# A change to a kernel

A Trainium2 kernel in Tile for eight cores. Each change is traced through the code before it is run; then its result is given, and at the end why.

## The inputs

From the reference program:

~~~python
D_MODEL = 1024
BATCH = 1
SEQ = 1024
DEPTH = 1
CHUNK = 64
Q_BLOCK = 128
N_HEADS = 8
HEAD_DIM = 128
D_ATT = N_HEADS * HEAD_DIM
D_RNN = D_MODEL
N_RNN_BLOCKS = 8
RNN_BLOCK = D_RNN // N_RNN_BLOCKS
CONV_WIDTH = 4
RG_C = 8.0
D_FF = -(-8 * D_MODEL // (3 * 256)) * 256
D_PLE = 256
DN_ALPHA = float((2 * DEPTH) ** 0.25)
DN_BETA = float((8 * DEPTH) ** -0.25)
LN_EPS = 1e-5
COLS = [D_ATT, D_ATT, D_ATT, N_HEADS, D_RNN, D_RNN, D_MODEL, D_MODEL]
N_IN = sum(COLS)
SPLITS = list(np.cumsum(COLS)[:-1].tolist())
kernel_name = "hybrid_fox_rglru_deepnorm_encoder"
_first_inputs = setup_float32
~~~

The reference program's inputs, by name, type and shape, before any split over the cores:

~~~text
x: bfloat16 [1, 1024, 1024]
p: bfloat16 [1, 1, 1024, 256]
ln_in_g: bfloat16 [1024]
ln_in_b: bfloat16 [1024]
w_in: bfloat16 [1, 1024, 7176]
b_forget: bfloat16 [1, 8]
conv_w: bfloat16 [1, 4, 1024]
conv_b: bfloat16 [1, 1024]
rg_w_a: bfloat16 [1, 8, 128, 128]
rg_b_a: bfloat16 [1, 1024]
rg_w_x: bfloat16 [1, 8, 128, 128]
rg_b_x: bfloat16 [1, 1024]
rg_lambda: bfloat16 [1, 1024]
w_branch_att: bfloat16 [1, 1024, 1024]
w_branch_rnn: bfloat16 [1, 1024, 1024]
b_merge: bfloat16 [1, 2, 1024]
w_out: bfloat16 [1, 1024, 1024]
ln_mix_g: bfloat16 [1, 1024]
ln_mix_b: bfloat16 [1, 1024]
w_ffn_in: bfloat16 [1, 1024, 5632]
w_ffn_out: bfloat16 [1, 2816, 1024]
ln_ffn_g: bfloat16 [1, 1024]
ln_ffn_b: bfloat16 [1, 1024]
w_ple: bfloat16 [1, 256, 1024]
w_ple_gate: bfloat16 [1, 1024, 1024]
b_ple_gate: bfloat16 [1, 1024]
ln_ple_g: bfloat16 [1, 1024]
ln_ple_b: bfloat16 [1, 1024]
~~~

## The kernel

This version passes the check below. Parts that the changes do not touch are left out, as marked.

~~~python
import math
from concourse import mybir
import concourse.bass as bass
from concourse.libnrt import PhysicalAddress, get_dma_mask_from_physical, logical_to_physical_core_id
from concourse.masks import make_identity
BF = mybir.dt.bfloat16
F32 = mybir.dt.float32
ACT = mybir.ActivationFunctionType
ALU = mybir.AluOpType
AX = mybir.AxisListType
ALPHA = float(2 ** 0.25)
EPS = 1e-5
SCALE = 1.0 / math.sqrt(128.0)
NEG = -1.0e30
ORD = {mybir.EngineType.PE, mybir.EngineType.Activation, mybir.EngineType.DVE, mybir.EngineType.SP}
MESH = ("core_a", "core_b", "hbm")
def input_shard_spec():
    return {
        "x": (None, MESH, None),
        "p": (None, None, MESH, None),
        "b_forget": (None, MESH),
        "conv_w": (None, None, MESH),
# ... lines 23 to 31 left out
def _target(arm, r):
    base = arm.logical - arm.logical % 8
    phys = logical_to_physical_core_id(base + r, arm.pa.node_id)
    return (PhysicalAddress.from_phys(phys, node_id=arm.pa.node_id),
            get_dma_mask_from_physical(arm.pa.phys, phys))
def _mask_to(arm, src, dst):
    base = arm.logical - arm.logical % 8
    a, b = (logical_to_physical_core_id(base + r, arm.pa.node_id) for r in (src, dst))
    return get_dma_mask_from_physical(a, b)
def kernel(tc, ins, outs):
    nc = tc.nc
    out = outs[0]
    ins = {k: v[tuple(slice(None) for _ in v.shape)] for k, v in ins.items()}
    x = ins["x"]
    G = [list(range(8))]
    POOL = mybir.EngineType.Pool
    with tc.sbuf_pool(name="sb", bufs=1) as sb, tc.psum_pool(name="ps", bufs=1) as ps, tc.sbuf_pool(name="ov", bufs=1) as ov:
        def T(shape, dt, name, **kw):
            return sb.tile(shape, dt, name=name, **kw)
        def bank(dt=F32):
            return ps.tile([128, 512 if dt == F32 else 1024], dt, name="bk", tag="bk", bufs=8)
        def two():
            return [bank(), bank()]
        sm = bank
        H2 = (slice(0, 512), slice(512, 1024))
        def w2():
            return T([128, 1024], BF, "w2", tag="w2", bufs=14)
        def w16():
            return T([128, 8, 1024], BF, "w16", tag="w16", bufs=3)
        def half_bf():
            return T([128, 512], BF, "hb16", tag="hb16", bufs=14)
        def half_f():
            return T([128, 512], F32, "hf32", tag="hf32", bufs=5)
        def f32buf(i):
            return ov.tile([128, 1024], F32, name="fb%d" % i, offset=4096 * i)
        pid = nc.sync.partition_id()
        hid_ = pid % 2
        SYNC = mybir.DependencyInfo(mybir.DependencyClass.Sync, mybir.DependencyReason.DATA)
        def after(inst, earlier):
            tc.add_manual_dep(inst.ins, earlier.ins.name, SYNC, reason="pace loads")
        loads = []
        gate = []
        def ld(o, src, depth=3, **kw):
            i = nc.sync.dma_start(out=o, in_=src, **kw)
            if len(loads) >= depth:
                after(i, loads[-depth])
            for g in gate:
                after(i, g)
            gate.clear()
            loads.append(i)
        xr = w2()
# ... lines 83 to 96 left out
        def load_slice(nm, off):
            w = w2()[:].rearrange("p (k c) -> p k c", c=128)
            ld(w, w_in[:, :, bass.ds(pid * 128 + off, 128)])
            wst[nm] = w
# ... lines 101 to 106 left out
        def load_w16(src, k0, k1):
            w = w16()
            v = src.rearrange("(k p) n -> p k n", p=128)
            for k in range(k0, k1):
                ld(w[:, k - k0, :], v[:, k, :])
            return w
        fsrc = ins["w_ffn_in"][0].rearrange("(k p) n -> p k n", p=128)
        w_fi = []
        def load_fi(k):
            if k < 5:
                w = T([128, 2, 1408], BF, "w_fi%d" % k)
            else:
                w = ov.tile([128, 2, 1408], BF, name="w_fi%d" % k, offset=5632 * (k - 5))
            for g in range(2):
                ld(w[:, g, :], fsrc[:, k, bass.ds(hid_ * 1408 + 2816 * g, 1408)])
            w_fi.append(w)
        ident = T([128, 128], BF, "ident")
        make_identity(nc, ident[:])
        trif = T([128, 128], F32, "trif")
        nc.gpsimd.memset(trif[:], 1.0)
        nc.gpsimd.affine_select(out=trif[:], in_=trif[:], compare_op=ALU.is_ge, fill=0.0, base=0,
                                pattern=[[1, 128]], channel_multiplier=-1)
        mskq = T([128, 128], BF, "mskq")
        nc.gpsimd.memset(mskq[:], 0.0)
        nc.gpsimd.affine_select(out=mskq[:], in_=mskq[:], compare_op=ALU.is_ge, fill=NEG, base=0,
                                pattern=[[-1, 128]], channel_multiplier=1)
        mskk = T([128, 128], BF, "mskk")
        nc.gpsimd.memset(mskk[:], 0.0)
        nc.gpsimd.affine_select(out=mskk[:], in_=mskk[:], compare_op=ALU.is_ge, fill=NEG, base=0,
                                pattern=[[1, 128]], channel_multiplier=-1)
        tiny = T([128, 1], F32, "tiny")
        nc.vector.memset(tiny[:], 1.0e-37)
        lnh = T([128, 1], F32, "lnh")
        nc.vector.memset(lnh[:], math.log(0.5))
        mhalf = T([128, 1], F32, "mhalf")
        nc.gpsimd.memset(mhalf[:], -0.5)
        cmean = T([128, 2], BF, "cmean")
        nc.vector.memset(cmean[:, 0:1], 1.0 / 1024)
        nc.vector.memset(cmean[:, 1:2], -1.0 / 1024)
        epst = T([1, 1], F32, "epst")
        nc.vector.memset(epst[:], EPS / (ALPHA * ALPHA))
        ones = T([128, 128], BF, "ones")
        nc.vector.memset(ones[:], 1.0)
        onesf = T([128, 128], F32, "onesf")
        nc.vector.memset(onesf[:], 1.0)
        identf = T([64, 64], F32, "identf")
        nc.vector.tensor_copy(out=identf[:], in_=ident[0:64, 0:64])
        sel = T([16, 8], BF, "sel")
        nc.vector.tensor_tensor(out=sel[:], in0=ident[0:16, 0:8], in1=ident[0:16, 8:16], op=ALU.add)
        U = T([128, 8192], BF, "U")
        d_all = [U[:, 4096 * h:4096 * h + 4096].rearrange("p (r f) -> p r f", r=8) for h in range(2)]
        hA = U[:, 0:4096].rearrange("p (r f) -> p r f", r=8)
        hB = U[:, 4096:8192].rearrange("p (r f) -> p r f", r=8)
        rcv = [T([128, 8, 128], BF, "rcv%d" % i) for i in range(4)]
        vc = T([128, 16], F32, "vc")
        vcb = T([128, 10], F32, "vcb")
        vcc = T([128, 32], F32, "vcc")
        def columns(dst, v, n):
            vt = sm(BF)
            nc.tensor.transpose(vt[:, 0:n], v[:], ident[0:n, 0:n])
            return nc.vector.tensor_copy(out=dst[:], in_=vt[:, 0:n])
        columns(vc, vecA, 16)
        def row_stats(y, eps, name, p=slice(0, 128)):
            st = T([128, 2, 6], F32, name + "st")
            for c in range(2):
                nc.vector.bn_stats(out=st[p, c, :], in_=y[c])
            mv = T([128, 2], F32, name + "mv")
            nc.vector.bn_aggr(out=mv[p, :], in_=st[p, :, :].rearrange("p a b -> p (a b)"))
            ve = T([128, 1], F32, name + "ve")
            nc.vector.tensor_scalar(out=ve[p, :], in0=mv[p, 1:2], scalar1=eps, scalar2=None, op0=ALU.add)
            rs = T([128, 1], F32, name + "rs")
            nc.gpsimd.tensor_tensor(out=rs[p, :], in0=ve[p, :], in1=mhalf[p, :], op=ALU.pow)
            return mv, rs
        warm_src = T([128, 512], BF, "warm_src")
        nc.vector.memset(warm_src[:], 0.0)
        def warm(n):
            t = bank()
            for _ in range(n):
                nc.tensor.matmul(t[:], ident[:], warm_src[:], start=True, stop=True)
        def ln_transposed(n, vc, vg, vb, dst, sp=5):
            ta, tb = sm(BF), sm(BF)
            for k in range(8):
                t = ta if k < sp else tb
                o = (k if k < sp else k - sp) * 128
                nc.tensor.transpose(t[:, o:o + 128], n[:, k * 128:(k + 1) * 128], ident[:])
            for k in range(8):
                t = ta if k < sp else tb
                o = (k if k < sp else k - sp) * 128
                if k >= sp:
                    nc.scalar.activation(out=dst[:, k, :], in_=t[:, o:o + 128], func=ACT.Identity,
                                         bias=vc[:, vb + k:vb + k + 1], scale=vc[:, vg + k:vg + k + 1])
                else:
                    last = nc.vector.tensor_scalar(out=dst[:, k, :], in0=t[:, o:o + 128],
                                                   scalar1=vc[:, vg + k:vg + k + 1],
                                                   scalar2=vc[:, vb + k:vb + k + 1], op0=ALU.mult, op1=ALU.add)
            return last
        with tc.collective(replica_groups=G,
                           shared_outs=[U[:]] + [r[:] for r in rcv], sems=8) as cc, tc.manual_schedule(engines=ORD):
            mv0, rs0 = row_stats([xr[:, 0:512], xr[:, 512:1024]], EPS, "l0")
            n0 = w2()
            for c in range(2):
                nc.vector.tensor_scalar(out=n0[:, H2[c]], in0=xr[:, H2[c]], scalar1=mv0[:, 0:1], scalar2=rs0[:],
                                        op0=ALU.subtract, op1=ALU.mult)
            warm(2)
            h0T = T([128, 8, 128], BF, "h0T")
            lastev = ln_transposed(n0, vc, 0, 8, h0T, sp=4)
            after(columns(vcb, vecB, 10), lastev)
            warm(8)
            for i, h in enumerate((hA, hB)):
                cc.remote_dma_broadcast_einops(h, h0T[:, 4 * i:4 * i + 4, :].rearrange("p k s -> p (k s)"),
                                               remote_sem=cc.sems[i], repeat="R p f -> S p R f")
            gate.append(lastev)
            gate.append(cc.last_trigger)
            ld(wvf[:, :, 0:128], w_in[:, :, bass.ds(pid * 128 + 2048, 128)])
            ld(wvf[:, :, 128:129], w_in[:, :, bass.ds(pid + 3072, 1)], allow_slow_non_contiguous=True)
            load_slice("k", 1024)
            rgw = T([128, 2, 128], BF, "rgw")
            ld(rgw[:, 0, :], ins["rg_w_a"][0, 0])
            ld(rgw[:, 1, :], ins["rg_w_x"][0, 0])
            for nm, off in (("ry", 4104), ("ga", 5128), ("gb", 6152)):
                load_slice(nm, off)
# ... lines 228 to 234 left out
            for k in range(5):
                load_fi(k)
            cc.wait_inc(cc.sems[0], 16, acquire=[hA])
            cc.wait_inc(cc.sems[1], 16, acquire=[hB])
            def hs(k, blk):
                return (hA if k < 4 else hB)[:, blk, (k % 4) * 128:(k % 4 + 1) * 128]
            def hmov(k, half):
                return (hA if k < 4 else hB)[:, 4 * half:4 * half + 4, (k % 4) * 128:(k % 4 + 1) * 128]
# ... lines 243 to 255 left out
            def proj_mm(t, nm, half, k):
                nc.tensor.matmul(t[:], wst[nm][:, k, :], hmov(k, half), start=(k == 0), stop=(k == 7))
            def proj(nm):
                t = two()
                for half in range(2):
                    for k in range(8):
                        proj_mm(t[half], nm, half, k)
                return t
            fq = []
            def queue(nm):
                t = [None, None]
                for half in range(2):
                    for k in range(8):
                        fq.append((nm, t, half, k))
                return t
            def fill(n):
                for _ in range(min(n, len(fq))):
                    nm, t, half, k = fq.pop(0)
                    if k == 0:
                        t[half] = bank()
                    proj_mm(t[half], nm, half, k)
# ... lines 277 to 295 left out
            V = T([128, 8, 129], BF, "V")
# ... lines 297 to 374 left out
            def score_max(i):
                L = (i + 1) * 128
                for c in range(0, L, 512):
                    e = min(L, c + 512)
                    n = e - c
                    t = bank()
                    nc.tensor.matmul(t[:, 0:n], qT[:, i * 128:(i + 1) * 128], kT[:, c:e], start=True, stop=e < L)
                    if e == L:
                        nc.tensor.matmul(t[:, n - 128:n], ident[:], mskq[:], start=False, stop=True)
                    nc.vector.tensor_tensor_reduce(out=t[:, 0:n], in0=t[:, 0:n], in1=ncb[:, c:e], scale=1.0,
                                                   scalar=mpos[:, i:i + 1] if c else -3.0e38, op0=ALU.add, op1=ALU.max,
                                                   accum_out=mpos[:, i:i + 1])
            def max_split(half):
                ii = slice(4 * half, 4 * half + 4)
                nc.vector.tensor_scalar(out=mhl[:, ii, 0], in0=mpos[:, ii], scalar1=-1.0, scalar2=None, op0=ALU.mult)
                nc.vector.scalar_tensor_tensor(out=mhl[:, ii, 1], in0=mpos[:, ii], scalar=-1.0, in1=mhl[:, ii, 0],
                                               op0=ALU.mult, op1=ALU.subtract)
            def max_rows(half):
                tp = sm(BF)
                for i in range(4):
                    nc.tensor.transpose(tp[0:2, i * 128:(i + 1) * 128], mhl[:, 4 * half + i, :], ident[:])
                nc.vector.tensor_copy(out=mT[:, half * 512:(half + 1) * 512], in_=tp[0:2, 0:512])
            probs = {}
            def score_exp(half, j):
                q0 = max(j * 128, half * 512)
                n = (half + 1) * 512 - q0
                s = sm()
                pT = half_bf()
                nc.tensor.matmul(s[:, 0:n], kT[:, j * 128:(j + 1) * 128], qT[:, q0:q0 + n], start=True, stop=False)
                if j >= 4 * half:
                    nc.tensor.matmul(s[:, 0:128], ident[:], mskk[:], start=False, stop=False)
                nc.tensor.matmul(s[:, 0:n], ones[0:2, :], mT[:, q0:q0 + n], start=False, stop=True)
                nc.scalar.activation(out=pT[:, 0:n], in_=s[:, 0:n], func=ACT.Exp, bias=negc[:, j:j + 1], scale=SCALE)
                probs[half, j] = (pT, q0)
            def weigh(half):
                acc = two()
                for b in range(4):
                    qb = 4 * half + b
                    o = (b % 2) * 129
                    for j in range(qb + 1):
                        pT, q0 = probs[half, j]
                        nc.tensor.matmul(acc[b // 2][:, o:o + 129], pT[:, qb * 128 - q0:qb * 128 - q0 + 128], V[:, j, :],
                                         start=(j == 0), stop=(j == qb))
                return acc
            def normalise(acc):
                accv = [t[:, 0:258].rearrange("p (b c) -> p b c", c=129) for t in acc]
                rec = T([128, 2, 2], F32, "rec", bufs=2)
                an = half_bf()
                for h in range(2):
                    nc.vector.reciprocal(out=rec[:, h, :], in_=accv[h][:, :, 128])
                    nc.vector.tensor_tensor(out=an[:, h * 256:(h + 1) * 256].rearrange("p (b c) -> p b c", c=128),
                                            in0=accv[h][:, :, 0:128],
                                            in1=rec[:, h, :].rearrange("p (b o) -> p b o", o=1).broadcast_to([128, 2, 128]),
                                            op=ALU.mult)
                return an
            def flip(an, half):
                at = sm(BF)
                for b in range(4):
                    nc.tensor.transpose(at[:, b * 128:(b + 1) * 128], an[:, b * 128:(b + 1) * 128], ident[:])
                nc.vector.tensor_copy(out=att[:, half * 512:(half + 1) * 512], in_=at[:, 0:512])
            def a2a(i, src):
                cc.remote_dma_broadcast_einops(rcv[i][:], src[:].rearrange("p (b s) -> p b s", s=128),
                                               remote_sem=cc.sems[3 if i == 3 else 2], rearrange="R p S f -> S p R f")
            ry = queue("ry")
            ga = queue("ga")
            gb = queue("gb")
            for i in range(4):
                score_max(i)
            max_split(0)
            fill(4)
            score_max(4)
            score_max(5)
# ... lines 447 to 454 left out
            max_split(1)
            nc.vector.scalar_tensor_tensor(out=th[:], in0=a2[:], scalar=1.0, in1=th[:], op0=ALU.add, op1=ALU.mult)
            acc0 = weigh(0)
            fill(2)
# ... lines 459 to 476 left out
            hst = th
            nc.vector.tensor_tensor_scan(out=hst[:], data0=av[:], data1=ti[:], initial=0.0, op0=ALU.mult, op1=ALU.add)
            gl = w2()
            fill(14)
            for h in range(2):
                nc.scalar.activation(out=gl[:, H2[h]], in_=ry[h][:], func=ACT.Gelu_apprx_tanh)
            nc.vector.tensor_tensor(out=gl[:], in0=hst[:], in1=gl[:], op=ALU.mult)
            a2a(2, gl)
            fill(48)
            for i, t in enumerate((ga, gb)):
                g = w2()
                for h in range(2):
                    nc.scalar.activation(out=g[:, H2[h]], in_=t[h][:], func=ACT.Tanh, bias=hb[:, 2 + i:3 + i],
                                         scale=0.5)
                nc.vector.tensor_scalar(out=g[:], in0=g[:], scalar1=1.0, scalar2=0.5 / ALPHA, op0=ALU.add,
                                        op1=ALU.mult)
                a2a(i, g)
            for k in range(5, 8):
                load_fi(k)
            cc.wait_inc(cc.sems[3], 16, acquire=[rcv[3][:]])
            cc.wait_inc(cc.sems[2], 48, acquire=[r[:] for r in rcv[0:3]])
            w_ple = []
            for k in range(2):
                w = w2()
                ld(w[:], ins["w_ple"][0, k * 128:(k + 1) * 128, :])
                w_ple.append(w)
            prT = sm(BF)
            for k in range(2):
                nc.tensor.transpose(prT[:, k * 128:(k + 1) * 128], pr[:, k * 128:(k + 1) * 128], ident[:])
            pTs = T([128, 2, 128], BF, "pTs")
            nc.vector.tensor_scalar(out=pTs[:].rearrange("p k s -> p (k s)"), in0=prT[:, 0:256], scalar1=0.5 / ALPHA,
                                    scalar2=None, op0=ALU.mult)
            mT_ = w2()[:].rearrange("p (m s) -> p m s", s=128)
            columns(vcc, vecC, 32)
            wide = []
            for i in range(4):
                w = T([128, 8, 64], BF, "wide%d" % i)
                nc.vector.tensor_copy(out=w[:], in_=vcc[:, 8 * i:8 * i + 8].rearrange(
                    "p (k o) -> p k o", o=1).broadcast_to([128, 8, 64]))
                wide.append(w[:].rearrange("p k s -> p (k s)"))
            RS = (slice(0, 64), slice(64, 128))
            EPS2 = EPS / (ALPHA * ALPHA)
            def run(g, ns=None):
                left = ns
                for cost in g:
                    if left is not None:
                        left -= cost
                        if left <= 0:
                            return
            def run_all(g):
                for _ in g:
                    pass
            def chain(*gs):
                for g in gs:
                    yield from g
            m1 = [half_bf() for _ in range(2)]
            def branch(h, w, i, post):
                for c in range(2):
                    t = bank()
                    for m in range(4):
                        mm = 4 * c + m
                        for k in range(8):
                            nc.tensor.matmul(t[:, m * 64:(m + 1) * 64], w[:, k, mm * 128:(mm + 1) * 128],
                                             rcv[i][:, k, RS[h]], start=(k == 0), stop=(k == 7))
                            yield 33
                    post(h, c, t)
            def gated(i, c, h):
                return rcv[i][:, 4 * c:4 * c + 4, RS[h]]
            merged = [half_bf() for _ in range(2)]
            def q256(t, c):
                return t[:, c * 256:(c + 1) * 256]
            def as3(ap):
                return ap.rearrange("p (m s) -> p m s", s=64)
            def post_a(h, c, t):
                nc.vector.tensor_tensor(out=as3(q256(m1[h], c)), in0=as3(t[:, 0:256]), in1=gated(0, c, h), op=ALU.mult)
            def post_b(h, c, t):
                m2 = half_bf()
                nc.vector.tensor_tensor(out=as3(m2[:, 0:256]), in0=as3(t[:, 0:256]), in1=gated(1, c, h), op=ALU.mult)
                nc.vector.tensor_tensor(out=q256(merged[h], c), in0=q256(m1[h], c), in1=m2[:, 0:256], op=ALU.add)
            def project(h, banks):
                for c in range(2):
                    t = bank()
                    banks.append(t)
                    for m in range(4):
                        mm = 4 * c + m
                        for k in range(8):
                            nc.tensor.matmul(t[:, m * 64:(m + 1) * 64], w_o[:, k, mm * 128:(mm + 1) * 128],
                                             merged[h][:, k * 64:(k + 1) * 64], start=(k == 0), stop=(k == 7))
                            yield 33
            def norm_columns(banks, res, g, b, dst, filler, name, fills=(1100, 900, 700)):
                y, sq = half_bf(), half_bf()
                for c in range(2):
                    nc.vector.tensor_tensor(out=as3(q256(y, c)), in0=as3(banks[c][:, 0:256]),
                                            in1=res[:, 4 * c:4 * c + 4, :], op=ALU.add)
                    nc.scalar.activation(out=q256(sq, c), in_=q256(y, c), func=ACT.Square)
                run(filler, fills[0])
                st = bank()
                for k in range(8):
                    nc.tensor.matmul(st[0:64, 0:2], y[:, k * 64:(k + 1) * 64], cmean[:], start=(k == 0), stop=(k == 7))
                nc.tensor.matmul(st[0:64, 2:3], onesf[0:1, 0:64], epst[:], start=True, stop=False)
                for k in range(8):
                    nc.tensor.matmul(st[0:64, 2:3], sq[:, k * 64:(k + 1) * 64], cmean[:, 0:1], start=False,
                                     stop=(k == 7))
                sc = T([64, 4], F32, name + "sc")
                dgs = T([64, 2, 64], F32, name + "dgs")
                nc.vector.tensor_copy(out=sc[:, 0:2], in_=st[0:64, 0:2])
                nc.vector.scalar_tensor_tensor(out=sc[:, 2:3], in0=sc[:, 0:1], scalar=sc[:, 1:2], in1=st[0:64, 2:3],
                                               op0=ALU.mult, op1=ALU.add)
                nc.gpsimd.tensor_tensor(out=sc[:, 3:4], in0=sc[:, 2:3], in1=mhalf[0:64, :], op=ALU.pow)
                nc.vector.tensor_scalar(out=dgs[:, 0, :], in0=identf[:], scalar1=sc[:, 1:2], scalar2=None, op0=ALU.mult)
                run(filler, fills[1])
                nc.tensor.matmul(st[:, 64:128], onesf[0:64, :], dgs[:, 0, :], start=True, stop=True)
                def spread(t, n):
                    return t.rearrange("p (o s) -> p o s", o=1).broadcast_to([128, n, 64])
                yc, t = half_bf(), half_bf()
                for c in range(2):
                    nc.vector.tensor_tensor(out=as3(q256(yc, c)), in0=as3(q256(y, c)), in1=spread(st[:, 64:128], 4),
                                            op=ALU.add)
                    if c == 0:
                        nc.vector.tensor_scalar(out=dgs[:, 1, :], in0=identf[:], scalar1=sc[:, 3:4], scalar2=None,
                                                op0=ALU.mult)
                nc.vector.tensor_tensor(out=yc[:], in0=yc[:], in1=g, op=ALU.mult)
                run(filler, fills[2])
                br = bank()
                nc.tensor.matmul(br[:, 0:64], onesf[0:64, :], dgs[:, 1, :], start=True, stop=True)
                nc.vector.tensor_tensor(out=as3(t[:]), in0=as3(yc[:]), in1=spread(br[:, 0:64], 8), op=ALU.mult)
                nc.vector.tensor_tensor(out=dst, in0=as3(t[:]), in1=as3(b), op=ALU.add)
            def swap(src, dst, sem):
                for arm in tc.SwitchCoreId([POOL]):
                    to, m = _target(arm, (arm.logical % 8) ^ 1)
                    cc.remote_dma_fused([bass.RemoteDMATransfer(dma_engine_mask=m, srcs=[src], dsts=[
                        bass.Dst(dst, rid=to.rid, pnc=to.pnc, write_sem=sem.sem)])])
                cc.wait_inc(sem, 16, acquire=[dst])
            h1T = [T([128, 8, 64], BF, "h1T%d" % h) for h in range(2)]
            h1pv = [U[:, 4096 * h:4096 * h + 512].rearrange("p (k s) -> p k s", k=8) for h in range(2)]
            fpp = [rcv[3][:].rearrange("p k s -> p (k s)")[:, H2[h]] for h in range(2)]
            pleT = T([128, 8, 128], BF, "pleT")
            def embed():
                for c in range(2):
                    t = bank()
                    for m in range(4):
                        for k in range(2):
                            nc.tensor.matmul(t[:, m * 128:(m + 1) * 128],
                                             w_ple[k][:, (4 * c + m) * 128:(4 * c + m + 1) * 128], pTs[:, k, :],
                                             start=(k == 0), stop=(k == 1))
                            yield 60
                    nc.scalar.copy(out=pleT[:, 4 * c:4 * c + 4, :], in_=t[:].rearrange("p (m s) -> p m s", s=128))
            run(branch(0, w_ba, 3, post_a))
# ... lines 625 to 627 left out
            run(project(0, y1[0]))
            fl1 = chain(branch(1, w_br, 2, post_b), embed(), project(1, y1[1]))
            norm_columns(y1[0], h0T[:, :, RS[0]], wide[0], wide[1], h1T[0][:], fl1, "a0")
            swap(h1T[0][:], h1pv[0], cc.sems[4])
            run(fl1)
            w_fo = load_w16(ins["w_ffn_out"][0], 0, 8)
            w_fo2 = []
            for f in range(8, 11):
                w = w2()
                ld(w[:], ins["w_ffn_out"][0, f * 128:(f + 1) * 128, :])
                w_fo2.append(w)
            w_pg = load_w16(ins["w_ple_gate"][0], 0, 8)
            bpg = w2()
            ld(bpg[0:1, :], ins["b_ple_gate"])
            pgr, pbr = half_bf(), half_bf()
            for t, nm in ((pgr, "ln_ple_g"), (pbr, "ln_ple_b")):
                for c in range(2):
                    ld(t[RS[c], :], ins[nm][:, H2[c]].broadcast_to([64, 512]))
            def fo(f):
                return w_fo[:, f, :] if f < 8 else w_fo2[f - 8]
            def hidden(hT, out):
                for f0, nf in ((0, 8), (8, 3)):
                    g, u = bank(), bank()
                    for w, t in ((0, g), (1, u)):
                        for f in range(nf):
                            for k in range(8):
                                nc.tensor.matmul(t[:, f * 64:(f + 1) * 64],
                                                 w_fi[k][:, w, (f0 + f) * 128:(f0 + f + 1) * 128], hT[:, k, :],
                                                 start=(k == 0), stop=(k == 7))
                                yield 33
                    n = nf * 64
                    tt, sg, hd = half_bf(), half_f(), half_bf()
                    nc.scalar.activation(out=tt[:, 0:n], in_=g[:, 0:n], func=ACT.Tanh, scale=0.5)
                    nc.vector.scalar_tensor_tensor(out=sg[:, 0:n], in0=tt[:, 0:n], scalar=1.0, in1=g[:, 0:n],
                                                   op0=ALU.add, op1=ALU.mult)
                    nc.vector.scalar_tensor_tensor(out=hd[:, 0:n], in0=sg[:, 0:n], scalar=0.5 / ALPHA, in1=u[:, 0:n],
                                                   op0=ALU.mult, op1=ALU.mult)
                    out.append(hd)
            def contract(hid, banks):
                for c in range(2):
                    t = bank()
                    banks.append(t)
                    for m in range(4):
                        mm = 4 * c + m
                        for f in range(11):
                            nc.tensor.matmul(t[:, m * 64:(m + 1) * 64], fo(f)[:, mm * 128:(mm + 1) * 128],
                                             hid[f // 8][:, f % 8 * 64:f % 8 * 64 + 64], start=(f == 0),
                                             stop=(f == 10))
                            yield 33
            def partial_out(hid, h):
                yp = []
                run(contract(hid, yp))
                fps = half_bf()
                nc.vector.tensor_copy(out=q256(fps, 0), in_=yp[0][:, 0:256])
                nc.scalar.copy(out=q256(fps, 1), in_=yp[1][:, 0:256])
                swap(fps[:], fpp[h], cc.sems[6 + h])
            def own_out(hid, h):
                y2 = []
                run(contract(hid, y2))
                rx2 = half_f()
                nc.vector.tensor_tensor(out=as3(rx2[:]), in0=h1T[h][:], in1=as3(fpp[h]), op=ALU.add)
                return y2, as3(rx2[:])
            own = [[], []]
            peer = [[], []]
            fl2 = hidden(h1T[0], own[0])
            norm_columns(y1[1], h0T[:, :, RS[1]], wide[0], wide[1], h1T[1][:], fl2, "a1")
            swap(h1T[1][:], h1pv[1], cc.sems[5])
            run(fl2)
            run(hidden(h1pv[0], peer[0]))
# ... lines 697 to 699 left out
            fl3 = hidden(h1T[1], own[1])
            norm_columns(y2a, ra, wide[2], wide[3], h2T[:, :, RS[0]], fl3, "b0")
            run(fl3)
            run(hidden(h1pv[1], peer[1]))
            partial_out(peer[1], 1)
            y2b, rb = own_out(own[1], 1)
            oh = [half_bf(), half_bf()]
            def gate(h, zg):
                for c in range(2):
                    t = bank()
                    zg.append(t)
                    for m in range(4):
                        d = slice((4 * c + m) * 128, (4 * c + m + 1) * 128)
                        nc.tensor.matmul(t[:, m * 64:(m + 1) * 64], bpg[0:1, d], ones[0:1, 0:64], start=True,
                                         stop=False)
                        yield 33
                        for k in range(8):
                            nc.tensor.matmul(t[:, m * 64:(m + 1) * 64], w_pg[:, k, d], h2T[:, k, RS[h]], start=False,
                                             stop=(k == 7))
                            yield 33
            def finish(h, zg):
                tz, e, u = half_bf(), half_bf(), half_f()
                y = T([128, 4, 3, 64], BF, "y3", bufs=2)
                sq = T([128, 4, 3, 64], BF, "sq3", bufs=2)
                for c in range(2):
                    k4 = slice(4 * c, 4 * c + 4)
                    nc.scalar.activation(out=q256(tz, c), in_=zg[c][:, 0:256], func=ACT.Tanh, scale=0.5)
                    nc.vector.scalar_tensor_tensor(out=as3(q256(e, c)), in0=as3(q256(tz, c)), scalar=1.0,
                                                   in1=pleT[:, k4, RS[h]], op0=ALU.add, op1=ALU.mult)
                    nc.vector.tensor_tensor(out=y[:, :, c, :], in0=as3(q256(e, c)), in1=h2T[:, k4, RS[h]],
                                            op=ALU.add)
                    if c == 0:
                        nc.gpsimd.tensor_copy(out=y[:, :, 2, :], in_=y[:, :, 0, :])
                for c in range(3):
                    nc.scalar.activation(out=sq[:, :, c, :], in_=y[:, :, c % 2, :], func=ACT.Square)
                yield
                def pair(t, k):
                    return t[:, k // 2, k % 2:k % 2 + 2, :].rearrange("p c s -> p (c s)")
                st, rows = bank(), bank()
                for k in range(8):
                    nc.tensor.matmul(st[:, 0:2], pair(y, k), cmean[:], start=(k == 0), stop=(k == 7))
                nc.tensor.matmul(st[:, 2:3], onesf[0:1, :], epst[:], start=True, stop=False)
                for k in range(8):
                    nc.tensor.matmul(st[:, 2:3], pair(sq, k), cmean[:, 0:1], start=False, stop=(k == 7))
                for m in range(4):
                    nc.tensor.matmul(rows[:, m * 128:(m + 1) * 128], pair(y, 2 * m), ident[:], start=True, stop=True)
                sc = T([128, 4], F32, "c%dsc" % h)
                nc.vector.tensor_copy(out=sc[:, 0:2], in_=st[:, 0:2])
                nc.vector.scalar_tensor_tensor(out=sc[:, 2:3], in0=sc[:, 0:1], scalar=sc[:, 1:2], in1=st[:, 2:3],
                                               op0=ALU.mult, op1=ALU.add)
                nc.gpsimd.tensor_tensor(out=sc[:, 3:4], in0=sc[:, 2:3], in1=mhalf[:], op=ALU.pow)
                nc.vector.scalar_tensor_tensor(out=u[:], in0=rows[:], scalar=sc[:, 0:1], in1=pgr[:],
                                               op0=ALU.subtract, op1=ALU.mult)
                nc.vector.scalar_tensor_tensor(out=oh[h][:], in0=u[:], scalar=sc[:, 3:4], in1=pbr[:],
                                               op0=ALU.mult, op1=ALU.add)
                for arm in tc.SwitchCoreId([POOL]):
                    me = arm.logical % 8
                    if me != 0:
                        to, m = _target(arm, 0)
                        cc.remote_dma_fused([bass.RemoteDMATransfer(dma_engine_mask=m, srcs=[oh[h][:]], dsts=[
                            bass.Dst(d_all[h][:, me, :], rid=to.rid, pnc=to.pnc, write_sem=cc.sems[h].sem)])])
                    else:
                        inc = sum(bin(_mask_to(arm, r, 0)).count("1") for r in range(1, 8))
                        cc.wait_inc(cc.sems[h], inc, acquire=[d_all[h][:, 1:8, :]])
            first = pid == 0
            outv = out[0].rearrange("(r h s) (c f) -> h c s r f", h=2, s=64, c=2)
            def store(h):
                for c in range(2):
                    nc.sync.dma_start(out=outv[h, c, :, 0, :], in_=oh[h][RS[c], :], cond=first)
                for c in range(2):
                    nc.sync.dma_start(out=outv[h, c, :, 1:8, :], in_=d_all[h][RS[c], 1:8, :], cond=first)
            zga, zgb = [], []
            fl4 = gate(0, zga)
            norm_columns(y2b, rb, wide[2], wide[3], h2T[:, :, RS[1]], fl4, "b1")
            run(fl4)
            fa, fb = finish(0, zga), finish(1, zgb)
            next(fa)
            run(gate(1, zgb))
            run_all(fa)
            next(fb)
            run_all(fb)
            store(0)
            store(1)
~~~

## The check

Each version is built for the chip and then run in the instruction-level simulator with its race detector on. The run must end, and the outputs must be finite and agree with the reference within bounds. A version can fail by a data race, a semaphore race, a deadlock, NaN or inf, wrong values, a read of memory that it has not written, or a refusal by the build. The simulator fills memory that was never written with NaN and refuses most reads of bytes that still belong to an earlier tile. Tile gives a tile its slot at its first write; tiles of one tag take their slots in the order in which the code first writes them, while other ready work may be reordered; a deadlock over slots is found when the kernel is built.

## Change 1, to the kernel above

~~~diff
--- before.py
+++ after.py
@@ -55,7 +55,7 @@
         sm = bank
         H2 = (slice(0, 512), slice(512, 1024))
         def w2():
-            return T([128, 1024], BF, "w2", tag="w2", bufs=14)
+            return T([128, 1024], BF, "w2", tag="w2", bufs=13)
         def w16():
             return T([128, 8, 1024], BF, "w16", tag="w16", bufs=3)
         def half_bf():
@@ -138,13 +138,18 @@
         nc.vector.memset(tiny[:], 1.0e-37)
         lnh = T([128, 1], F32, "lnh")
         nc.vector.memset(lnh[:], math.log(0.5))
-        mhalf = T([128, 1], F32, "mhalf")
-        nc.gpsimd.memset(mhalf[:], -0.5)
         cmean = T([128, 2], BF, "cmean")
         nc.vector.memset(cmean[:, 0:1], 1.0 / 1024)
         nc.vector.memset(cmean[:, 1:2], -1.0 / 1024)
-        epst = T([1, 1], F32, "epst")
-        nc.vector.memset(epst[:], EPS / (ALPHA * ALPHA))
+        mhalf = T([128, 1], F32, "mhalf")
+        nc.gpsimd.memset(mhalf[:], -0.5)
+        eps2 = EPS / (ALPHA * ALPHA)
+        fr, ex = math.frexp(eps2)
+        hi = math.ldexp(round(fr * 256) / 256, ex)
+        epsc = T([128, 1], BF, "epsc")
+        nc.vector.memset(epsc[:], 0.0)
+        nc.vector.memset(epsc[0:1, :], hi)
+        nc.vector.memset(epsc[32:33, :], eps2 - hi)
         ones = T([128, 128], BF, "ones")
         nc.vector.memset(ones[:], 1.0)
         onesf = T([128, 128], F32, "onesf")
@@ -166,16 +171,21 @@
             nc.tensor.transpose(vt[:, 0:n], v[:], ident[0:n, 0:n])
             return nc.vector.tensor_copy(out=dst[:], in_=vt[:, 0:n])
         columns(vc, vecA, 16)
+        def rsqrt(o, var, eps=None):
+            n = var.shape[0]
+            if eps:
+                ve = T([n, 1], F32, "ve")
+                nc.vector.tensor_scalar(out=ve[:], in0=var, scalar1=eps, scalar2=None, op0=ALU.add)
+                var = ve[:]
+            nc.gpsimd.tensor_tensor(out=o, in0=var, in1=mhalf[0:n, :], op=ALU.pow)
         def row_stats(y, eps, name, p=slice(0, 128)):
             st = T([128, 2, 6], F32, name + "st")
             for c in range(2):
                 nc.vector.bn_stats(out=st[p, c, :], in_=y[c])
             mv = T([128, 2], F32, name + "mv")
             nc.vector.bn_aggr(out=mv[p, :], in_=st[p, :, :].rearrange("p a b -> p (a b)"))
-            ve = T([128, 1], F32, name + "ve")
-            nc.vector.tensor_scalar(out=ve[p, :], in0=mv[p, 1:2], scalar1=eps, scalar2=None, op0=ALU.add)
             rs = T([128, 1], F32, name + "rs")
-            nc.gpsimd.tensor_tensor(out=rs[p, :], in0=ve[p, :], in1=mhalf[p, :], op=ALU.pow)
+            rsqrt(rs[p, :], mv[p, 1:2], eps)
             return mv, rs
         warm_src = T([128, 512], BF, "warm_src")
         nc.vector.memset(warm_src[:], 0.0)
@@ -201,7 +211,7 @@
                                                    scalar2=vc[:, vb + k:vb + k + 1], op0=ALU.mult, op1=ALU.add)
             return last
         with tc.collective(replica_groups=G,
-                           shared_outs=[U[:]] + [r[:] for r in rcv], sems=8) as cc, tc.manual_schedule(engines=ORD):
+                           shared_outs=[U[:]] + [r[:] for r in rcv], sems=9) as cc, tc.manual_schedule(engines=ORD):
             mv0, rs0 = row_stats([xr[:, 0:512], xr[:, 512:1024]], EPS, "l0")
             n0 = w2()
             for c in range(2):
@@ -434,7 +444,7 @@
                 nc.vector.tensor_copy(out=att[:, half * 512:(half + 1) * 512], in_=at[:, 0:512])
             def a2a(i, src):
                 cc.remote_dma_broadcast_einops(rcv[i][:], src[:].rearrange("p (b s) -> p b s", s=128),
-                                               remote_sem=cc.sems[3 if i == 3 else 2], rearrange="R p S f -> S p R f")
+                                               remote_sem=cc.sems[3 if i >= 2 else 2], rearrange="R p S f -> S p R f")
             ry = queue("ry")
             ga = queue("ga")
             gb = queue("gb")
@@ -491,10 +501,11 @@
                 nc.vector.tensor_scalar(out=g[:], in0=g[:], scalar1=1.0, scalar2=0.5 / ALPHA, op0=ALU.add,
                                         op1=ALU.mult)
                 a2a(i, g)
+            gate.append(cc.last_trigger)
             for k in range(5, 8):
                 load_fi(k)
-            cc.wait_inc(cc.sems[3], 16, acquire=[rcv[3][:]])
-            cc.wait_inc(cc.sems[2], 48, acquire=[r[:] for r in rcv[0:3]])
+            cc.wait_inc(cc.sems[3], 32, acquire=[r[:] for r in rcv[2:4]])
+            cc.wait_inc(cc.sems[2], 32, acquire=[r[:] for r in rcv[0:2]])
             w_ple = []
             for k in range(2):
                 w = w2()
@@ -506,7 +517,6 @@
             pTs = T([128, 2, 128], BF, "pTs")
             nc.vector.tensor_scalar(out=pTs[:].rearrange("p k s -> p (k s)"), in0=prT[:, 0:256], scalar1=0.5 / ALPHA,
                                     scalar2=None, op0=ALU.mult)
-            mT_ = w2()[:].rearrange("p (m s) -> p m s", s=128)
             columns(vcc, vecC, 32)
             wide = []
             for i in range(4):
@@ -515,7 +525,6 @@
                     "p (k o) -> p k o", o=1).broadcast_to([128, 8, 64]))
                 wide.append(w[:].rearrange("p k s -> p (k s)"))
             RS = (slice(0, 64), slice(64, 128))
-            EPS2 = EPS / (ALPHA * ALPHA)
             def run(g, ns=None):
                 left = ns
                 for cost in g:
@@ -573,7 +582,7 @@
                 st = bank()
                 for k in range(8):
                     nc.tensor.matmul(st[0:64, 0:2], y[:, k * 64:(k + 1) * 64], cmean[:], start=(k == 0), stop=(k == 7))
-                nc.tensor.matmul(st[0:64, 2:3], onesf[0:1, 0:64], epst[:], start=True, stop=False)
+                nc.tensor.matmul(st[0:64, 2:3], ones[:, 0:64], epsc[:], start=True, stop=False)
                 for k in range(8):
                     nc.tensor.matmul(st[0:64, 2:3], sq[:, k * 64:(k + 1) * 64], cmean[:, 0:1], start=False,
                                      stop=(k == 7))
@@ -582,7 +591,7 @@
                 nc.vector.tensor_copy(out=sc[:, 0:2], in_=st[0:64, 0:2])
                 nc.vector.scalar_tensor_tensor(out=sc[:, 2:3], in0=sc[:, 0:1], scalar=sc[:, 1:2], in1=st[0:64, 2:3],
                                                op0=ALU.mult, op1=ALU.add)
-                nc.gpsimd.tensor_tensor(out=sc[:, 3:4], in0=sc[:, 2:3], in1=mhalf[0:64, :], op=ALU.pow)
+                rsqrt(sc[:, 3:4], sc[:, 2:3])
                 nc.vector.tensor_scalar(out=dgs[:, 0, :], in0=identf[:], scalar1=sc[:, 1:2], scalar2=None, op0=ALU.mult)
                 run(filler, fills[1])
                 nc.tensor.matmul(st[:, 64:128], onesf[0:64, :], dgs[:, 0, :], start=True, stop=True)
@@ -637,8 +646,11 @@
                 ld(w[:], ins["w_ffn_out"][0, f * 128:(f + 1) * 128, :])
                 w_fo2.append(w)
             w_pg = load_w16(ins["w_ple_gate"][0], 0, 8)
-            bpg = w2()
-            ld(bpg[0:1, :], ins["b_ple_gate"])
+            bpg = T([8, 128], BF, "bpg")
+            ld(bpg[:], ins["b_ple_gate"].rearrange("o (k p) -> (o k) p", p=128))
+            blk = T([8, 8, 64], BF, "blk")
+            nc.vector.tensor_copy(out=blk[:], in_=ident[0:8, 0:8].rearrange("p (k o) -> p k o", o=1).broadcast_to(
+                [8, 8, 64]))
             pgr, pbr = half_bf(), half_bf()
             for t, nm in ((pgr, "ln_ple_g"), (pbr, "ln_ple_b")):
                 for c in range(2):
@@ -667,12 +679,16 @@
                 for c in range(2):
                     t = bank()
                     banks.append(t)
-                    for m in range(4):
+                    if c == 0:
+                        nc.tensor.matmul(t[:, 0:256], ident[:], warm_src[:, 0:256], start=True, stop=False)
+                        yield 110
+                    for m, fs in [(m, fs) for fs in ((range(8), range(8, 11)) if c == 0 else (range(11),))
+                                  for m in range(4)]:
                         mm = 4 * c + m
-                        for f in range(11):
+                        for f in fs:
                             nc.tensor.matmul(t[:, m * 64:(m + 1) * 64], fo(f)[:, mm * 128:(mm + 1) * 128],
-                                             hid[f // 8][:, f % 8 * 64:f % 8 * 64 + 64], start=(f == 0),
-                                             stop=(f == 10))
+                                             hid[f // 8][:, f % 8 * 64:f % 8 * 64 + 64],
+                                             start=(f == 0 and c == 1), stop=(f == 10 and (c == 1 or m == 3)))
                             yield 33
             def partial_out(hid, h):
                 yp = []
@@ -708,14 +724,13 @@
                 for c in range(2):
                     t = bank()
                     zg.append(t)
+                    nc.tensor.matmul(t[:, 0:256], bpg[:], blk[:, 4 * c:4 * c + 4, :], start=True, stop=False)
+                    yield 120
                     for m in range(4):
                         d = slice((4 * c + m) * 128, (4 * c + m + 1) * 128)
-                        nc.tensor.matmul(t[:, m * 64:(m + 1) * 64], bpg[0:1, d], ones[0:1, 0:64], start=True,
-                                         stop=False)
-                        yield 33
                         for k in range(8):
                             nc.tensor.matmul(t[:, m * 64:(m + 1) * 64], w_pg[:, k, d], h2T[:, k, RS[h]], start=False,
-                                             stop=(k == 7))
+                                             stop=(k == 7 and m == 3))
                             yield 33
             def finish(h, zg):
                 tz, e, u = half_bf(), half_bf(), half_f()
@@ -738,7 +753,7 @@
                 st, rows = bank(), bank()
                 for k in range(8):
                     nc.tensor.matmul(st[:, 0:2], pair(y, k), cmean[:], start=(k == 0), stop=(k == 7))
-                nc.tensor.matmul(st[:, 2:3], onesf[0:1, :], epst[:], start=True, stop=False)
+                nc.tensor.matmul(st[:, 2:3], ones[:], epsc[:], start=True, stop=False)
                 for k in range(8):
                     nc.tensor.matmul(st[:, 2:3], pair(sq, k), cmean[:, 0:1], start=False, stop=(k == 7))
                 for m in range(4):
@@ -747,29 +762,40 @@
                 nc.vector.tensor_copy(out=sc[:, 0:2], in_=st[:, 0:2])
                 nc.vector.scalar_tensor_tensor(out=sc[:, 2:3], in0=sc[:, 0:1], scalar=sc[:, 1:2], in1=st[:, 2:3],
                                                op0=ALU.mult, op1=ALU.add)
-                nc.gpsimd.tensor_tensor(out=sc[:, 3:4], in0=sc[:, 2:3], in1=mhalf[:], op=ALU.pow)
+                rsqrt(sc[:, 3:4], sc[:, 2:3])
                 nc.vector.scalar_tensor_tensor(out=u[:], in0=rows[:], scalar=sc[:, 0:1], in1=pgr[:],
                                                op0=ALU.subtract, op1=ALU.mult)
-                nc.vector.scalar_tensor_tensor(out=oh[h][:], in0=u[:], scalar=sc[:, 3:4], in1=pbr[:],
-                                               op0=ALU.mult, op1=ALU.add)
+                for c, sem in pieces(h):
+                    nc.vector.scalar_tensor_tensor(out=oh[h][:, c], in0=u[:, c], scalar=sc[:, 3:4], in1=pbr[:, c],
+                                                   op0=ALU.mult, op1=ALU.add)
+                    collect(h, c, sem)
+            def pieces(h):
+                return ((H2[0], cc.sems[0]),) if h == 0 else ((slice(0, 256), cc.sems[1]), (slice(256, 512), cc.sems[8]))
+            def collect(h, c, sem):
                 for arm in tc.SwitchCoreId([POOL]):
                     me = arm.logical % 8
                     if me != 0:
                         to, m = _target(arm, 0)
-                        cc.remote_dma_fused([bass.RemoteDMATransfer(dma_engine_mask=m, srcs=[oh[h][:]], dsts=[
-                            bass.Dst(d_all[h][:, me, :], rid=to.rid, pnc=to.pnc, write_sem=cc.sems[h].sem)])])
+                        cc.remote_dma_fused([bass.RemoteDMATransfer(dma_engine_mask=m, srcs=[oh[h][:, c]], dsts=[
+                            bass.Dst(d_all[h][:, me, c], rid=to.rid, pnc=to.pnc, write_sem=sem.sem)])])
                     else:
                         inc = sum(bin(_mask_to(arm, r, 0)).count("1") for r in range(1, 8))
-                        cc.wait_inc(cc.sems[h], inc, acquire=[d_all[h][:, 1:8, :]])
+                        cc.wait_inc(sem, inc, acquire=[d_all[h][:, 1:8, c]])
             first = pid == 0
             outv = out[0].rearrange("(r h s) (c f) -> h c s r f", h=2, s=64, c=2)
             def store(h):
                 for c in range(2):
                     nc.sync.dma_start(out=outv[h, c, :, 0, :], in_=oh[h][RS[c], :], cond=first)
-                for c in range(2):
-                    nc.sync.dma_start(out=outv[h, c, :, 1:8, :], in_=d_all[h][RS[c], 1:8, :], cond=first)
+                for f, _ in pieces(h):
+                    for c in range(2):
+                        nc.sync.dma_start(out=outv[h, c, :, 1:8, f], in_=d_all[h][RS[c], 1:8, f], cond=first)
             zga, zgb = [], []
-            fl4 = gate(0, zga)
+            def idle(n):
+                t = bank()
+                for _ in range(n):
+                    nc.tensor.matmul(t[:], ident[:], warm_src[:], start=True, stop=True)
+                    yield 216
+            fl4 = chain(gate(0, zga), idle(4))
             norm_columns(y2b, rb, wide[2], wide[3], h2T[:, :, RS[1]], fl4, "b1")
             run(fl4)
             fa, fb = finish(0, zga), finish(1, zgb)
~~~

### Trace

1. Hunks in order.
 - `w2` goes from 14 slots to 13.
 - `epst` becomes `epsc` [128,1] bf16, with a memset of 0, then rows 0 and 32. `mhalf` moves.
 - `rsqrt` wraps the pow, and the `ve` tile moves into it.
 - `sems=9`.
 - `a2a` puts i=2 on `sems[3]`.
 - `gate.append(cc.last_trigger)` is added before `load_fi(5..7)`. The waits become 32 and 32.
 - `mT_` and `EPS2` are removed.
 - Both variance groups open with `ones` and `epsc`.
 - `bpg` becomes [8,128], and `blk` [8,8,64] is new.
 - `contract` for c=0 opens with a zero matmul over columns 0:256 and splits f.
 - `gate()` opens with one bias matmul.
 - `finish` writes `oh[h]` in pieces, each followed by `collect`. `sems[8]` is used for columns 256:512 of h=1.
 - `store` follows the pieces. `idle(4)` takes a `bk` bank.

2. Slots of `w2`. Does 13 leave a load waiting on a tile that is freed only behind it? `mT_ = w2()[:]...` has no printed write, so it never held a slot. `bpg = w2()` was the last `w2` of the program, held until the end, and is now outside the tag. Late demand is `w_ple` (2) and `w_fo2` (3), after the attention tiles and gates are sent, so it falls by one. Early demand lies partly in lines left out and cannot be totalled. The printed early users include `xr`, `n0` and the projection slices, and `n0` and `xr` die before the k and later slices are consumed. No printed line shows 14 live at once. This stays a residual doubt. Space: one slot returns 2048 bytes per partition, while `bpg` adds 256 and `blk` 1024.

3. Epsilon. eps2 = 1e-5/1.414 = 7.07e-6. `round(fr * 256) / 256` leaves at most 8 significant bits, which bf16 holds exactly, and `eps2 - hi` goes to row 32 with its own rounding, far below tolerance. All 128 rows are written first by the 0.0 memset, and the two row memsets start at partitions 0 and 32. The matmul `ones[:, 0:64]` with `epsc[:]` has K=128, M=64, N=1 and sums hi + rest into each output row. `start=True` clears the bank's bits, but the group in columns 0:2 is already finished, and the data of a cleared column stays, as the Trainium skill's PSUM page says. The following `sq` matmuls, `start=False`, address column 2, whose bit the opener set. In `finish`, M=128 gives the same outcome.

4. `rsqrt`. For `row_stats`, var is `mv[p, 1:2]`, n=128, and `ve` is written whole before pow reads it. For `norm_columns`, n=64 gives `mhalf[0:64, :]`; for `finish`, n=128. All operands of the GpSimd pow are SBUF tiles. The variance is moved to `sc` by VectorE first, so no PSUM operand reaches GpSimd. Closed.

5. Exchange semaphores. Each `a2a` raises its semaphore by 16, shown by the old 16 for one and 48 for three. Now transfers 2 and 3 give 32 on `sems[3]`, and 0 and 1 give 32 on `sems[2]`. Could a wait be met by a partial mix? 32 is the full sum of both senders' sets, so nothing below full delivery meets it. The acquire lists `rcv[2:4]` and `rcv[0:2]` match the transfers. The first readers, `branch(0, w_ba, 3, post_a)` and `gated(0, ...)`, come after both waits.

6. The name `gate`. At `gate.append(cc.last_trigger)` it is still the list; `def gate(h, zg)` executes much later, and no `ld` call follows that def, since `store` uses `nc.sync.dma_start` directly. The load of fi 5 then waits for the trigger of `a2a(1, g)`. Does that trigger need anything behind this load on the SP queue? It needs the `gb` matmuls and Tanh, whose weights were loaded earlier. `w_ple` and the rest wait behind it, but are used only afterwards. No cycle.

7. `contract`, c=0. The opener is `ident` times `warm_src[:, 0:256]`, zeroed by memset: 256 columns of 0 with bits set on all quadrants. Then m=0..3 with f=0..7, then m=0..3 with f=8..10, all `start=False`, because `f == 0 and c == 1` is false. Example: m=2, f=9 adds into columns 128:192 with `hid[1][:, 64:128]`. Each column receives 11 products plus 0. The only stop is at m=3, f=10; the skill's PSUM page says `last_mm` has no observable effect, so the unmarked m=0..2 regions hold complete sums. For c=1, `fs` is `range(11)`: each m has its own start at f=0 and stop at f=10, each group finished before the next clears bits. Correct.

8. `gate()`. `blk` is the 8×8 identity spread over 64 columns. The opener yields out[p, m*64+s] = bpg[4c+m, p], and `bpg[k, p]` is bias k*128+p, which is the `d` slice of that m. K=8, both operands start at partition 0, N=256. The `w_pg` products then add onto set bits. `bpg` is wholly loaded by `ld(bpg[:], ...)` and `blk` wholly written by VectorE from `ident`.

9. `idle`. Gate yields 2×(120+32×33)=2352, so within the 2700 of fills idle can begin before `br`. Banks then live: `zga` 2, `st` 1, idle 1, `br` 1, plus at most the two of `y2b`: 7 of 8. Its operands are `ident` and `warm_src`, and its output is read by nobody.

10. Pieces. `pieces` and `collect` are defined after `finish` but before `next(fa)` executes its body. h=0 has one piece of 512; h=1 has 0:256 on `sems[1]` and 256:512 on `sems[8]`, which exists with nine. Senders write `d_all[1][:, me, c]` with the matching `sem`, and core 0 waits for the same `inc` per piece over r=1..7, so the two totals cannot mix. VectorE writes columns 256:512 of `oh[1]` while the first DMA reads 0:256: disjoint bytes. Does core 0's Pool wait in `fa` block a peer? Peers only send to core 0 from there and wait for nothing from it, so the wait ends. `store(1)` reads `d_all[1][RS[c], 1:8, f]` as [64,7,256] into the same f of `outv`, covering both halves, and each half is acquired.

11. Weighing. No fault is found in the printed lines. The riskiest new access is the accumulation by `start=False` in `contract`, closed by the opener over columns 0:256 of the same bank; next is the split collection, closed by `cc.wait_inc(sem, inc, acquire=[d_all[h][:, 1:8, c]])`. The unseen `w2` users leave a small chance of a slot deadlock. The forecast is that it passes.

Verdict before the run: it passes the check (chance of passing: 85 in 100).

### Result

The version passed the check.

## Why change 1 passed

A near version failed with a semaphore race:

~~~text
concourse.bass_interp.WorkerRaceCondition: Worker process crashed during simulation: 1 (exit code 1)
Worker 1 raised bass_rust.SemaphoreRace: core 5 (I-5916) increments semaphore 104:collective_3_88 from 48 to 56 and is ordered neither after PE's earlier waits for it nor after every update those waits counted: on hardware it may be what one of them saw instead.
~~~

From that version to this one:

~~~diff
--- before.py
+++ after.py
@@ -212,5 +212,5 @@
             return last
         with tc.collective(replica_groups=G,
-                           shared_outs=[U[:]] + [r[:] for r in rcv], sems=8) as cc, tc.manual_schedule(engines=ORD):
+                           shared_outs=[U[:]] + [r[:] for r in rcv], sems=9) as cc, tc.manual_schedule(engines=ORD):
             mv0, rs0 = row_stats([xr[:, 0:512], xr[:, 512:1024]], EPS, "l0")
             n0 = w2()
@@ -771,5 +771,5 @@
                     collect(h, c, sem)
             def pieces(h):
-                return ((H2[0], cc.sems[0]),) if h == 0 else ((slice(0, 256), cc.sems[1]), (slice(256, 512), cc.sems[3]))
+                return ((H2[0], cc.sems[0]),) if h == 0 else ((slice(0, 256), cc.sems[1]), (slice(256, 512), cc.sems[8]))
             def collect(h, c, sem):
                 for arm in tc.SwitchCoreId([POOL]):
~~~

The riskiest place is the second piece of the last send to core 0, because most of the nine semaphores already served earlier transfers. The line that keeps it right is `(slice(256, 512), cc.sems[8])`, a slot that no other printed line uses.

The near version put that piece on `cc.sems[3]`. There, `cc.wait_inc(cc.sems[3], 32, acquire=[r[:] for r in rcv[2:4]])` makes readers on each core wait for 32. After the exchange, the printed `swap` calls talk only to `(arm.logical % 8) ^ 1`, so nothing printed tells core 5 that core 0's PE has passed that wait. The message reports core 5's increment, 48 to 56, as ordered neither after PE's earlier waits nor after the updates they counted. The PE that waited is likely that of core 0, the destination. From 32, two earlier steps of 8 would give 48.

Reusing `cc.sems[0]` and `cc.sems[1]` is sound: core 0's gates, sent by `a2a(i, g)`, are computed from `hA` and `hB`, read after both waits. Core 5 needs those gates before it can finish, so its late increments follow core 0's old waits. The rule, from the message: a remote increment must be ordered after the earlier waits on its slot, or after every update that those waits counted.

On a chip. No chip run of this version is shown, and a pass in the simulator leaves that open.

The trace in hindsight. The forecast was right, but the deciding question was not asked. Step 10 noted that `sems[8]` "exists with nine" and that the pieces' totals "cannot mix"; it never compared the pieces with the earlier 16-count waits on `sems[0]` and `sems[1]`, and so missed why the gates received from core 0 make that reuse safe.

Step 10 is false in "core 0's Pool wait in `fa`": this `cc.wait_inc`, without `block_collective=True`, executes nothing; this core's later reads and writes of the acquired buffers, here the stores, wait.

The recounts hold: 2352 in step 9, 11 products in step 7, 32 and 32 in step 5. Step 2 rested on left-out lines; the pass settles its doubt over 13 slots for the build.

To carry over. When a later remote send is given a semaphore that already had a wait, check that some message from the waiting core reaches every sender after that wait, or that the later send is ordered after every increment that wait counted, not merely that the totals add up.
